# A change to a kernel

A Trainium2 kernel in Tile for eight cores. Each change is traced through the code before it is run; then its result is given, and at the end why.

## The inputs

From the reference program:

~~~python
D_MODEL = 1024
BATCH = 1
SEQ = 1024
DEPTH = 1
CHUNK = 64
EPS = 1e-6
SSM_HEADS = 16
SSM_HEAD_DIM = 64
SSM_D_INNER = SSM_HEADS * SSM_HEAD_DIM
SSM_GROUPS = 2
SSM_STATE = 128
SSM_CONV = 4
SSM_XBC = SSM_D_INNER + 2 * SSM_GROUPS * SSM_STATE
GDN_HEADS = 8
GDN_DK = 128
GDN_DV = 128
GDN_KEY = GDN_HEADS * GDN_DK
GDN_VAL = GDN_HEADS * GDN_DV
GDN_CONV = 4
GDN_QKV = 2 * GDN_KEY + GDN_VAL
D_FF = 4 * D_MODEL
FFN_CONV = 3
PLE_DIM = 256
IN_SIZES = (SSM_D_INNER, SSM_XBC, SSM_HEADS, GDN_QKV, GDN_VAL, GDN_HEADS, GDN_HEADS, 2 * D_MODEL)
IN_SPLITS = tuple(sum(IN_SIZES[:j + 1]) for j in range(len(IN_SIZES) - 1))
D_IN = sum(IN_SIZES)
kernel_name = 'hybrid_ssd_deltanet_parallel_gated_block'
~~~

The reference program's inputs, by name, type and shape, before any split over the cores:

~~~text
x: bfloat16 [1, 1024, 1024]
p: bfloat16 [1, 1, 1024, 256]
g_mix_pre: bfloat16 [1, 1024]
w_in: bfloat16 [1, 1024, 8736]
conv_ssm_w: bfloat16 [1, 4, 1536]
conv_ssm_b: bfloat16 [1, 1536]
ssm_dt_bias: bfloat16 [1, 16]
ssm_a_log: bfloat16 [1, 16]
ssm_d: bfloat16 [1, 16]
ssm_norm_g: bfloat16 [1, 1024]
conv_gdn_w: bfloat16 [1, 4, 3072]
gdn_dt_bias: bfloat16 [1, 8]
gdn_a_log: bfloat16 [1, 8]
gdn_norm_g: bfloat16 [1, 128]
w_br_ssm: bfloat16 [1, 1024, 1024]
w_br_gdn: bfloat16 [1, 1024, 1024]
w_out: bfloat16 [1, 1024, 1024]
g_mix_post: bfloat16 [1, 1024]
g_ffn_pre: bfloat16 [1, 1024]
w_ffn_gate: bfloat16 [1, 1024, 4096]
w_ffn_up: bfloat16 [1, 1024, 4096]
conv_ffn_w: bfloat16 [1, 3, 4096]
conv_ffn_b: bfloat16 [1, 4096]
w_ffn_down: bfloat16 [1, 4096, 1024]
g_ffn_post: bfloat16 [1, 1024]
w_ple_gate: bfloat16 [1, 1024, 1024]
w_ple_proj: bfloat16 [1, 256, 1024]
g_ple_post: bfloat16 [1, 1024]
~~~

## The kernel

This version passes the check below.

~~~python
import contextlib
import numpy as np
import ml_dtypes
import concourse.bass as bass
from concourse import mybir
from concourse.kernels.custom_comms.mesh import (
    tile_mesh_allgather_device,
    tile_mesh_alltoall_device,
)
F = mybir.ActivationFunctionType
ALU = mybir.AluOpType
BF = mybir.dt.bfloat16
F32 = mybir.dt.float32
G8 = [list(range(8))]
P = 128
S = 1024
D = 1024
HW = 130
EPS = 1e-6
NEG = -1e30
LNEXP = "natural_log_exp_and_others"
def input_shard_spec():
    ax = ("core_a", "core_b", "hbm")
    return {"x": (None, ax, None), "p": (None, None, ax, None)}
def _consts():
    i = np.arange(128)[:, None]
    j = np.arange(128)[None, :]
    mats = [
        (i == j) * 1.0,
        np.ones((128, 128)),
        (i <= j) * 1.0,
        np.where(j >= i, 0.0, NEG),
        np.where(j > i, 0.0, NEG),
    ]
    for b in (1, 2, 4, 8, 16, 32, 64):
        low = (i // (2 * b) == j // (2 * b)) & (i % (2 * b) >= b) & (j % (2 * b) < b)
        mats.append((i == j) * 1.0 - low * 1.0)
    low = (i // 2 == j // 2) & (j % 2 >= 1) & (i % 2 < 1)
    mats.append((i == j) * 1.0 - low * 1.0)
    sel = ((i % 16) == np.arange(16)[None, :]) * 1.0
    mats.append(sel)
    return np.concatenate(mats, axis=1).astype(ml_dtypes.bfloat16)
def _bc(ap, n, axis):
    shape = list(ap.shape)
    a = ap.unsqueeze(axis)
    shape.insert(axis, n)
    return a.to_broadcast(shape)
def kernel(tc, ins, outs):
    nc = tc.nc
    out = outs[0]
    x_d = ins["x"][0]
    w_in = ins["w_in"][0]
    gpid = nc.gpsimd.partition_id()
    ggrp = gpid // 4
    tpid = nc.tensor.partition_id()
    tq = tpid % 4
    ACT = mybir.EngineType.Activation
    DVE = mybir.EngineType.DVE
    NOSYNC = mybir.DependencyInfo(mybir.DependencyClass.NoSync, mybir.DependencyReason.DATA)
    cdram = nc.inline_tensor(_consts(), name="kconsts")
    fl = np.ones((8, 2), dtype=np.float32)
    fl[0, 0] = 0.0
    fl[0, 1] = fl[4, 1] = 0.0
    flag_d = nc.inline_tensor(fl, name="kflag")
    es = contextlib.ExitStack()
    big = es.enter_context(tc.sbuf_pool(name="big", bufs=1))
    ps = es.enter_context(tc.psum_pool(name="ps", bufs=1))
    def size(shape, dt):
        n = 2 if dt == BF else 4
        for s in shape[1:]:
            n *= s
        return (n + 31) // 32 * 32
    def at(name, shape, dt, off):
        return big.tile(shape, dt, name=name, offset=off)
    class Region:
        def __init__(self, start):
            self.o = start
        def __call__(self, name, shape, dt):
            o = self.o
            self.o += size(shape, dt)
            return at(name, shape, dt, o)
    NB = {"pj": 2, "m": 3, "f": 3}
    def bank(tag="m", shape=None, dt=F32):
        return ps.tile(shape or [P, 512], dt, name=f"ps_{tag}", tag=tag, bufs=NB[tag])
    v, s_, t_, g_ = nc.vector, nc.scalar, nc.tensor, nc.gpsimd
    def after(insts, target, reason):
        for x in insts if isinstance(insts, list) else [insts]:
            tc.add_manual_dep(
                x.ins, target.ins.name,
                mybir.DependencyInfo(mybir.DependencyClass.Sync, mybir.DependencyReason.DATA),
                reason=reason,
            )
    rp = Region(0)
    cst = rp("cst", [P, 13 * 128 + 16], BF)
    ident = cst[:, 0:128]
    ones = cst[:, 128:256]
    ucum = cst[:, 256:384]
    negi = cst[:, 384:512]
    negs = cst[:, 512:640]
    dmask = [cst[:, 640 + 128 * k:768 + 128 * k] for k in range(7)]
    dmask1t = cst[:, 640 + 128 * 7:640 + 128 * 8]
    sel = cst[0:32, 13 * 128:13 * 128 + 16]
    prg = rp("prg", [8, 128], BF)
    prA = rp("prA", [28, 128], BF)
    prB = rp("prB", [64, 128], BF)
    pr2 = rp("pr2", [96, 128], BF)
    gT = rp("gT", [P, 8], F32)
    pTA = rp("pTA", [P, 28], F32)
    pTB = rp("pTB", [P, 64], F32)
    cwT = rp("cwT", [P, 96], F32)
    scal = rp("scal", [P, 8], BF)
    flagt = rp("flagt", [P, 2], F32)
    epst = rp("epst", [P, 1], F32)
    ones1 = rp("ones1", [P, 1], F32)
    scr = rp("scr", [P, 8], F32)
    uf = rp("uf", [P, 128], F32)
    onesf = rp("onesf", [P, 128], F32)
    recvy = rp("recvy", [P, 8, HW], BF)
    recvg = rp("recvg", [P, 8, HW], BF)
    recvm = rp("recvm", [P, 8, 2 * HW], BF)
    xT = rp("xT", [P, 8, HW], BF)
    ysn = rp("ysn", [P, 8, HW], BF)
    sqb = rp("sqb", [P, 8, HW], BF)
    xrow = rp("xrow", [P, 1024], BF)
    stat = rp("stat", [P, 4 * HW], F32)
    prow = rp("prow", [P, 256], BF)
    pT = rp("pT", [P, 2, 128], BF)
    ppr = rp("ppr", [P, 1024], BF)
    cols = rp("cols", [P, 416], F32)
    dD = rp("dD", [P, 128], BF)
    dgx = rp("dgx", [P, 2, 128], BF)
    vts = rp("vts", [32, 128], BF)
    vtg = rp("vtg", [32, 128], BF)
    vhl = rp("vhl", [P, 2, 16], BF)
    vhl2 = rp("vhl2", [P, 2, 16], BF)
    wsm = rp("wsm", [P, 8, 4], BF)
    sendy = rp("sendy", [P, 8, HW], BF)
    sendg = rp("sendg", [P, 8, HW], BF)
    sendm = rp("sendm", [P, 8, 2 * HW], BF)
    rp2 = Region(rp.o)
    rp.o += 1056
    wb_off = rp.o
    wbs = rp("wbs", [P, 8, 1024], BF)
    wbg = rp("wbg", [P, 8, 1024], BF)
    wpp = at("wpp", [P, 2, 1024], BF, wb_off + 24576)
    gple = at("gple", [P, 1024], BF, wb_off + 28672)
    def tiles(r, dct):
        return [r(n, sh, BF) for n, sh in dct]
    CH = [P, 8, 128]
    a_off = rp.o
    ra = Region(a_off)
    Wt = {}
    for nm in ("k", "q", "v", "xs", "B", "C"):
        Wt[nm] = ra("W" + nm, CH, BF)
    dg = ra("dg", [P, 12, 128], BF)
    wo = at("wo", [P, 8, 1024], BF, a_off)
    b_off = a_off + 16384
    rb = Region(b_off)
    hT = [rb(f"hT{i}", [P, 8, 512], BF) for i in range(2)]
    for nm in ("z", "gate", "mg0", "mg1"):
        Wt[nm] = rb("W" + nm, CH, BF)
    c_off = rb.o
    rc = Region(c_off)
    TT, Fm, X, XT, E1, E2, Eq = tiles(rc, [(n, CH) for n in ("TT", "Fm", "X", "XT", "E1", "E2", "Eq")])
    kT, qT, vT = tiles(rc, [(n, [P, S]) for n in ("kT", "qT", "vT")])
    vk = rc("vk", [P, 8, 256], BF)
    ksq = at("ksq", [P, S], BF, c_off + 2048)
    qsq = at("qsq", [P, S], BF, c_off + 4096)
    g_off = rc.o
    rg = Region(g_off)
    accs = [at(f"acc{i}", [P, 1024], F32, g_off + 4096 * i) for i in range(2)]
    uw = rg("uw", [P, 8, 256], BF)
    Qe, MT, St, kd, qkT, qdT = tiles(rg, [(n, CH) for n in ("Qe", "MT", "St", "kd", "qkT", "qdT")])
    gs = rg("gs", [P, S], BF)
    osq = [rg(f"osq{i}", [P, 512], BF) for i in range(2)]
    orl = [rg(f"orl{i}", [P, 512], F32) for i in range(2)]
    d_off = rg.o
    rd = Region(d_off)
    Ea = tiles(rd, [("Ea0", CH), ("Ea1", CH)])
    Lh = tiles(rd, [("Lh0", CH), ("Lh1", CH)])
    BT, CT = tiles(rd, [("BT", [P, S]), ("CT", [P, S])])
    Brow, xdt, xdd = tiles(rd, [(n, CH) for n in ("Brow", "xdt", "xdd")])
    Mh = tiles(rd, [("Mh0", CH), ("Mh1", CH)])
    prev = rd("prev", CH, BF)
    assert rd.o == d_off + 24576
    xsT, zs = tiles(rd, [("xsT", [P, S]), ("zs", [P, S])])
    Ch = tiles(rd, [("Ch0", CH), ("Ch1", CH)])
    mr = [rd(f"mr{i}", [P, 512], BF) for i in range(2)]
    pads = [rd(f"pad{i}", [P, 3 + 1024], BF) for i in range(3)]
    osg = [at(f"osg{i}", [P, 512], F32, rd.o - 6240 + 2048 * i) for i in range(2)]
    end_all = rd.o
    assert end_all <= 212800, end_all
    padq = at("padq", [P, 2, 260], BF, rd.o - 4160)
    bcs = rp2("bcs", [P, 528], BF)
    bcr = at("bcr", [P, 8, 528], BF, d_off + 12288)
    xsr = at("xsr", CH, BF, rd.o - 6240 - 2048)
    mine = [at(f"mine{i}", [P, 512], BF, d_off + 1024 * i) for i in range(2)]
    xn = at("xn", [P, 1024], BF, d_off + 2048)
    re = Region(d_off + 24576)
    x1 = re("x1", [P, 8, HW], F32)
    tmpa = re("tmpa", [P, 8, HW], F32)
    mixT = re("mixT", [P, 8, HW], BF)
    h2 = re("h2", [P, 8, HW], BF)
    assert re.o <= 212800, re.o
    def wload(nm, off, cnt, dst=None):
        dst = Wt[nm][:] if dst is None else dst
        return nc.sync.dma_start(out=dst, in_=w_in[:, bass.ds(off, cnt)].rearrange("(k p) f -> p k f", p=128))
    s_.dma_start(out=xrow[:], in_=x_d[:, :])
    nc.sync.dma_start(out=cst[:, 0:128], in_=cdram[:, 0:128])
    g_.dma_start(out=prg[:], in_=ins["g_mix_pre"][0, :].rearrange("(r c) -> r c", c=128))
    nc.sync.dma_start(out=cst[:, 128:], in_=cdram[:, 128:])
    pid = nc.sync.partition_id()
    grp = pid // 4
    offs = {
        "k": pid * 128 + 3600, "v": pid * 128 + 4624, "q": pid * 128 + 2576,
        "xs": pid * 128 + 1024, "B": grp * 128 + 2048, "C": grp * 128 + 2304,
        "gate": pid * 128 + 5648, "z": pid * 128, "mg0": pid * 128 + 6688, "mg1": pid * 128 + 7712,
    }
    v.memset(epst[:], EPS)
    v.memset(ones1[:], 1.0)
    for p_ in pads:
        v.memset(p_[:, 0:3], 0.0)
    s_.preload_act_table_set(LNEXP)
    wload("k", offs["k"], 128)
    wload(None, pid + 6672, 1, wsm[:, :, 0:1])
    wload(None, pid + 6680, 1, wsm[:, :, 1:2])
    wload(None, pid * 2 + 2560, 2, wsm[:, :, 2:4])
    wload("q", offs["q"], 128)
    nc.sync.dma_start(out=scal[:, 0:2], in_=ins["ssm_dt_bias"][0, bass.ds(pid * 2, 2)].partition_broadcast(P))
    nc.sync.dma_start(out=scal[:, 2:4], in_=ins["ssm_a_log"][0, bass.ds(pid * 2, 2)].partition_broadcast(P))
    nc.sync.dma_start(out=scal[:, 6:7], in_=ins["gdn_dt_bias"][0, bass.ds(pid, 1)].partition_broadcast(P))
    nc.sync.dma_start(out=scal[:, 7:8], in_=ins["gdn_a_log"][0, bass.ds(pid, 1)].partition_broadcast(P))
    nc.sync.dma_start(out=scal[:, 4:6], in_=ins["ssm_d"][0, bass.ds(pid * 2, 2)].partition_broadcast(P))
    cg = ins["conv_gdn_w"][0]
    cs = ins["conv_ssm_w"][0]
    cb = ins["conv_ssm_b"]
    for a, o in ((1, 1024), (0, 0), (2, 2048)):
        g_.dma_start(out=prA[4 * a:4 * a + 4, :], in_=cg[:, bass.ds(gpid * 128 + o, 128)])
    g_.dma_start(out=prA[12:16, :], in_=cs[:, bass.ds(gpid * 128, 128)])
    g_.dma_start(out=prA[16:20, :], in_=cs[:, bass.ds(ggrp * 128 + 1024, 128)])
    g_.dma_start(out=prA[20:24, :], in_=cs[:, bass.ds(ggrp * 128 + 1280, 128)])
    nc.sync.dma_start(out=prA[24:25, :], in_=cb[0:1, bass.ds(pid * 128, 128)])
    nc.sync.dma_start(out=prA[25:26, :], in_=cb[0:1, bass.ds(grp * 128 + 1024, 128)])
    nc.sync.dma_start(out=prA[26:27, :], in_=cb[0:1, bass.ds(grp * 128 + 1280, 128)])
    nc.sync.dma_start(out=prA[27:28, :], in_=ins["gdn_norm_g"][0:1, :])
    late = []
    late.append(wload("v", offs["v"], 128))
    for nm in ("xs", "B", "C", "z", "gate", "mg0", "mg1"):
        late.append(wload(nm, offs[nm], 128))
    late.append(nc.sync.dma_start(out=flagt[:], in_=flag_d[bass.ds(pid, 1), :].to_broadcast([P, 2])))
    r8 = lambda nme: ins[nme][0, :].rearrange("(r c) -> r c", c=128)
    for o, nme, n in ((0, "g_mix_post", 8), (8, "g_ffn_pre", 8), (16, "g_ffn_post", 8), (24, "ssm_norm_g", 8), (32, "conv_ffn_b", 32)):
        late.append(nc.sync.dma_start(out=prB[o:o + n, :], in_=r8(nme)))
    late.append(nc.sync.dma_start(out=pr2[:], in_=ins["conv_ffn_w"][0].rearrange("t (r c) -> (t r) c", c=128)))
    late.append(nc.sync.dma_start(out=prow[:], in_=ins["p"][0, 0, :, :]))
    for dst, nme in ((wbs, "w_br_ssm"), (wbg, "w_br_gdn")):
        late.append(nc.sync.dma_start(out=dst[:], in_=ins[nme][0].rearrange("(k p) f -> p k f", p=128)))
    C = {}
    co = [0]
    def col(name, n):
        o = co[0]
        co[0] += n
        C[name] = cols[:, o:o + n]
        return C[name]
    def rsq(dst, src, scale):
        s_.activation(dst, src, F.Ln, scale=scale, bias=epst[:])
        s_.activation(dst, dst, F.Exp, scale=-0.5)
    man = contextlib.ExitStack()
    man.enter_context(tc.manual_schedule(engines={ACT}))
    ss = col("ss", 1)
    rs = col("rs", 1)
    s_.activation(xn[:], xrow[:], F.Square, accum_out=ss)
    rsq(rs, ss, 1.0 / D)
    pg_ = bank("m", [P, 8], BF)
    t_.transpose(pg_[:], prg[:], ident[0:8, 0:8])
    v.tensor_copy(gT[:], pg_[:])
    v.tensor_scalar(dgx[:, 0, :], ident, rs, None, ALU.mult)
    v.scalar_tensor_tensor(dgx[:, 1, :], ident, rs, dgx[:, 0, :], ALU.mult, ALU.subtract)
    for i in range(2):
        pt = bank("f", [P, 4, 128], F32)
        for k in range(4):
            kk = i * 4 + k
            for d in range(2):
                t_.matmul(pt[:, k, :], xrow[:, kk * 128:(kk + 1) * 128], dgx[:, d, :], start=k == 0 and d == 0, stop=d == 1, skip_group_check=True)
        m3 = mine[i][:].rearrange("p (k t) -> p k t", k=4)
        if i == 0:
            v.tensor_tensor(m3, pt[:], _bc(gT[:, 0:4], 128, 2), ALU.mult)
        else:
            for k in range(4):
                lastev = s_.activation(m3[:, k, :], pt[:, k, :], F.Copy, scale=gT[:, 4 + k:5 + k])
        tile_mesh_allgather_device(tc, hT[i][:], mine[i][:], "R p f -> S p R f", replica_groups=G8)
    hk = [hT[k // 4][:].rearrange("p r (k t) -> p r k t", k=4)[:, :, k % 4, :] for k in range(8)]
    v.tensor_copy(uf[:], ucum)
    v.memset(onesf[:], 1.0)
    pt = bank("f", [P, 8, 128], BF)
    for k in range(8):
        ti = t_.transpose(pt[:, k, :], xrow[:, k * 128:(k + 1) * 128], ident)
        if k == 0:
            after(ti, lastev, "gather first")
    v.tensor_copy(xT[:, :, 2:HW], pt[:])
    pp = bank("f", [P, 28], BF)
    t_.transpose(pp[:], prA[:], ident[0:28, 0:28])
    v.tensor_copy(pTA[:], pp[:])
    def prc(i):
        return pTA[:, i:i + 1]
    for j in range(12):
        g_.tensor_scalar(dg[:, j, :], ident, prc(12 + j), None, ALU.mult)
    def proj(nm, hf, evac):
        pt = bank("pj", [P, 4, 128], F32)
        for k in range(8):
            i = t_.matmul(pt[:], Wt[nm][:, k, :], hk[k][:, hf * 4:(hf + 1) * 4, :], start=k == 0, stop=k == 7)
        evac(pt[:].rearrange("p r t -> p (r t)"), hf)
        return i
    def pad_ev(pad):
        def ev(pt, hf):
            s_.copy(pad[:, 3 + hf * 512:3 + (hf + 1) * 512], pt)
        return ev
    def conv_v(pad, acc, wbase, lo=0, n=1024):
        a = acc[:, lo:lo + n]
        i = v.tensor_scalar(a, pad[:, lo:lo + n], prc(wbase), None, ALU.mult)
        for j in range(1, 4):
            v.scalar_tensor_tensor(a, pad[:, lo + j:lo + j + n], prc(wbase + j), a, ALU.mult, ALU.add)
        return i
    def conv_t(pad, d0, dst, hf, bias):
        pt = bank("f")
        for j in range(4):
            t_.matmul(pt[:], dg[:, d0 + j, :], pad[:, j + hf * 512:j + hf * 512 + 512], start=j == 0, stop=j == 3)
        s_.activation(dst[:, hf * 512:(hf + 1) * 512], pt[:], F.Silu, bias=prc(bias))
    def c8(g2):
        return slice(g2 * 4, g2 * 4 + 4)
    def tl(c):
        return slice(c * 128, (c + 1) * 128)
    def h3(a, g2):
        return a[:, g2 * 512:(g2 + 1) * 512].rearrange("p (c f) -> p c f", c=4)
    def vrow(dst, hl, src):
        v.tensor_copy(hl[:, 0, :].rearrange("p (c f) -> p c f", f=2), src)
        v.tensor_tensor(hl[:, 1, :].rearrange("p (c f) -> p c f", f=2), src, hl[:, 0, :].rearrange("p (c f) -> p c f", f=2), ALU.subtract)
        pt = bank("m", [32, 128], BF)
        t_.transpose(pt[:], hl[:].rearrange("p a b -> p (a b)"), ident)
        return v.tensor_copy(dst[:], pt[:])
    def rowa(vt, f, g2, raw, tag):
        pt = bank(tag, [P, 4, 128], F32)
        for c in range(4):
            j = (g2 * 4 + c) * 2 + f
            t_.matmul(pt[:, c, :], sel[:, j:j + 1].to_broadcast([32, 128]), vt[:], start=c == 0, stop=raw is not None, skip_group_check=True)
        if raw is not None:
            s_.activation(raw[:, c8(g2), :], pt[:], F.Exp)
        return pt
    def rowm(pt, g2, mask, dst, bias):
        t_.matmul(pt[:], ident, _bc(mask, 4, 1), start=False, stop=True, skip_group_check=True)
        for c in range(4):
            cc = g2 * 4 + c
            s_.activation(dst[:, cc, :], pt[:, c, :], F.Exp, bias=bias(cc))
    first = proj("k", 0, pad_ev(pads[0]))
    after(late, first, "bulk loads behind the gather")
    proj("k", 1, pad_ev(pads[0]))
    conv_v(pads[0], accs[0], 4)
    pcol = bank("f", [P, 8, 4], F32)
    for t in range(8):
        for k in range(8):
            t_.matmul(pcol[:, t, :], hk[k][:, t, :], wsm[:, k, :], start=k == 0, stop=k == 7)
    x4 = col("x4", 32).rearrange("p (c f) -> p c f", f=4)
    dtb = col("dtb", 3)
    v.tensor_copy(dtb[:, 0:1], scal[:, 6:7])
    v.tensor_copy(dtb[:, 1:3], scal[:, 0:2])
    v.tensor_scalar(x4[:, :, 0:1], pcol[:, :, 0:1], -1.0, None, ALU.mult)
    v.tensor_tensor(x4[:, :, 1:4], pcol[:, :, 1:4], _bc(dtb, 8, 1), ALU.add)
    ax = col("ax", 32).rearrange("p (c f) -> p c f", f=4)
    v.scalar_tensor_tensor(ax[:], x4[:], -1.0, x4[:], ALU.mult, ALU.min)
    coef = col("coef", 3)
    s_.activation(coef[:, 0:1], scal[:, 7:8], F.Exp)
    s_.activation(coef[:, 1:3], scal[:, 2:4], F.Exp)
    v.tensor_scalar(coef[:], coef[:], -1.0, None, ALU.mult)
    s_.activation(ax[:], ax[:], F.Exp)
    s_.activation(ax[:], ax[:], F.Ln, bias=ones1[:])
    sp = col("sp", 32).rearrange("p (c f) -> p c f", f=4)
    v.scalar_tensor_tensor(sp[:], x4[:], 0.0, ax[:], ALU.max, ALU.add)
    vals = col("vals", 24).rearrange("p (c f) -> p c f", f=3)
    v.tensor_tensor(vals[:], sp[:, :, 1:4], _bc(coef, 8, 1), ALU.mult)
    pcum = bank("f", [P, 48], F32)
    vflat = vals.rearrange("p c f -> p (c f)")
    t_.matmul(pcum[:, 0:24], uf[:], vflat, start=True, stop=True)
    t_.matmul(pcum[:, 24:48], onesf[:], vflat, start=True, stop=True)
    cum = col("cum", 24).rearrange("p (c f) -> p c f", f=3)
    last = col("last", 24).rearrange("p (c f) -> p c f", f=3)
    v.tensor_copy(cum[:], pcum[:, 0:24].rearrange("p (c f) -> p c f", f=3))
    v.tensor_copy(last[:], pcum[:, 24:48].rearrange("p (c f) -> p c f", f=3))
    nac = col("nac", 16).rearrange("p (c f) -> p c f", f=2)
    v.tensor_scalar(nac[:], cum[:, :, 1:3], -1.0, None, ALU.mult)
    vrow(vts, vhl, cum[:, :, 1:3])
    for hf in range(2):
        proj("q", hf, pad_ev(pads[1]))
    conv_v(pads[1], accs[1], 0)
    for hf in range(2):
        proj("v", hf, pad_ev(pads[2]))
    s_.activation(kT[:], accs[0][:], F.Silu)
    v.tensor_tensor(ksq[:], kT[:], kT[:], ALU.mult)
    s_.activation(qT[:], accs[1][:], F.Silu)
    v.tensor_tensor(qsq[:], qT[:], qT[:], ALU.mult)
    pn = bank("m", [P, 16], F32)
    for t in range(8):
        t_.matmul(pn[:, t:t + 1], ksq[:, tl(t)], ones[:, 0:1], start=True, stop=True)
    for t in range(8):
        t_.matmul(pn[:, 8 + t:9 + t], qsq[:, tl(t)], ones[:, 0:1], start=True, stop=True)
    s_.preload_act_table_set(LNEXP)
    lnr = col("lnr", 16)
    s_.activation(lnr[:], pn[:], F.Ln, bias=epst[:])
    v.tensor_scalar(lnr[:], lnr[:], -0.5, None, ALU.mult)
    lnrk = lnr[:, 0:8]
    lnrq = lnr[:, 8:16]
    gc = cum[:, :, 0]
    V = col("V", 16).rearrange("p (c f) -> p c f", f=2)
    bias1 = col("bias1", 8)
    t1 = col("t1", 8)
    lnb = col("lnb", 8)
    v.tensor_scalar(lnb[:], sp[:, :, 0], -1.0, None, ALU.mult)
    v.tensor_tensor(t1[:], gc, lnb[:], ALU.add)
    v.tensor_tensor(V[:, :, 0], t1[:], lnrk, ALU.add)
    v.scalar_tensor_tensor(V[:, :, 1], lnrq, -0.5 * float(np.log(128.0)), gc, ALU.add, ALU.add)
    v.tensor_tensor(bias1[:], lnrk, gc, ALU.subtract)
    vlast = vrow(vtg, vhl2, V[:])
    ex = col("ex", 8 * 7)
    b8 = lambda i, n=1: ex[:, 8 * i:8 * (i + n)]
    v.tensor_copy(b8(0), lnb[:])
    v.tensor_copy(b8(1), V[:, :, 0])
    v.tensor_tensor(b8(2), bias1[:], last[:, :, 0], ALU.add)
    v.tensor_copy(ex[:, 24:40].rearrange("p (c f) -> p c f", f=2), last[:, :, 1:3])
    v.tensor_tensor(ex[:, 40:56].rearrange("p (c f) -> p c f", f=2), last[:, :, 1:3], cum[:, :, 1:3], ALU.subtract)
    dl = col("dl", 8)
    exo = col("exo", 56)
    units = [(vts, h, g2, Ea[h], Lh[h], lambda cc, h=h: nac[:, cc, h:h + 1]) for h in range(2) for g2 in range(2)]
    units += [(vtg, 1, g2, Eq, E2, lambda cc: C["bias1"][:, cc:cc + 1]) for g2 in range(2)]
    live = []
    def unit(i):
        vt, f, g2, raw, dst, bias = units[i]
        live.append(rowa(vt, f, g2, raw, "f"))
    def unit_end(i):
        vt, f, g2, raw, dst, bias = units[i]
        rowm(live[i], g2, negi, dst, bias)
    unit(0)
    unit(1)
    proj("xs", 0, pad_ev(pads[0]))
    proj("xs", 1, pad_ev(pads[0]))
    pts = [rowa(vtg, 0, g2, None, "m") for g2 in range(2)]
    for g2 in range(2):
        rowm(pts[g2], g2, negs, E1, lambda cc: bias1[:, cc:cc + 1])
    s_.activation(exo[:], ex[:], F.Exp)
    s_.activation(dl[:], last[:, :, 0], F.Exp)
    beta = exo[:, 0:8]
    kbes = exo[:, 8:16]
    kds = exo[:, 16:24]
    decl = exo[:, 24:40].rearrange("p (c f) -> p c f", f=2)
    v.tensor_scalar(kbes, kbes, -1.0, None, ALU.mult)
    dts = sp[:, :, 2:4]
    xds = col("xds", 16).rearrange("p (c f) -> p c f", f=2)
    v.tensor_tensor(xds[:], dts, exo[:, 40:56].rearrange("p (c f) -> p c f", f=2), ALU.mult)
    for g2 in range(2):
        pt = bank("m", [P, 4, 128], F32)
        for c in range(4):
            t_.matmul(pt[:, c, :], kT[:, tl(g2 * 4 + c)], kT[:, tl(g2 * 4 + c)], start=True, stop=True)
        v.tensor_tensor(TT[:, c8(g2), :], pt[:], E1[:, c8(g2), :], ALU.mult)
        v.tensor_tensor(TT[:, c8(g2), :], TT[:, c8(g2), :], _bc(ident, 4, 1), ALU.add)
    for g2 in range(2):
        pt = bank("m", [P, 4, 128], F32)
        for c in range(4):
            t_.matmul(pt[:, c, :], TT[:, g2 * 4 + c, :], ident, start=True, stop=True)
        v.tensor_tensor(X[:, c8(g2), :], pt[:], _bc(dmask[0], 4, 1), ALU.mult)
        v.tensor_tensor(XT[:, c8(g2), :], TT[:, c8(g2), :], _bc(dmask1t, 4, 1), ALU.mult)
    cv = conv_v(pads[2], accs[0], 8, 0, 512)
    tc.add_manual_dep(cv.ins, vlast.ins.name, NOSYNC, reason="chain first")
    cv = conv_v(pads[2], accs[0], 8, 512, 512)
    tc.add_manual_dep(cv.ins, vlast.ins.name, NOSYNC, reason="chain first")
    unit_end(0)
    unit_end(1)
    unit(2)
    unit(3)
    def qk_stage(g2):
        pt = bank("f", [P, 4, 128], F32)
        for c in range(4):
            t_.matmul(pt[:, c, :], kT[:, tl(g2 * 4 + c)], qT[:, tl(g2 * 4 + c)], start=True, stop=True)
        v.tensor_tensor(qkT[:, c8(g2), :], pt[:], E2[:, c8(g2), :], ALU.mult)
        g_.tensor_tensor(qdT[:, c8(g2), :], h3(qT, g2), Eq[:, c8(g2), :], ALU.mult)
    def rows_stage(g2):
        pk = bank("f", [P, 4, 128], BF)
        pv = bank("f", [P, 4, 128], BF)
        for c in range(4):
            t_.transpose(pk[:, c, :], kT[:, tl(g2 * 4 + c)], ident)
            t_.transpose(pv[:, c, :], vT[:, tl(g2 * 4 + c)], ident)
        bsl = lambda a: _bc(a[:, c8(g2)], 128, 2)
        v.tensor_tensor(vk[:, c8(g2), 0:128], pv[:], bsl(beta), ALU.mult)
        v.tensor_tensor(vk[:, c8(g2), 128:256], pk[:], bsl(kbes), ALU.mult)
        v.tensor_tensor(kd[:, c8(g2), :], pk[:], bsl(kds), ALU.mult)
    def level(lv):
        fs = []
        for g2 in range(2):
            pt = bank("m", [P, 4, 128], F32)
            for c in range(4):
                t_.matmul(pt[:, c, :], TT[:, g2 * 4 + c, :], X[:, g2 * 4 + c, :], start=True, stop=True)
            v.tensor_tensor(Fm[:, c8(g2), :], pt[:], _bc(dmask[lv], 4, 1), ALU.mult)
        for g2 in range(2):
            if lv < 6:
                px = bank("m", [P, 4, 128], F32)
                for c in range(4):
                    t_.matmul(px[:, c, :], XT[:, g2 * 4 + c, :], Fm[:, g2 * 4 + c, :], start=True, stop=True)
                s_.copy(X[:, c8(g2), :], px[:])
            px2 = bank("m", [P, 4, 128], F32)
            for c in range(4):
                t_.matmul(px2[:, c, :], Fm[:, g2 * 4 + c, :], XT[:, g2 * 4 + c, :], start=True, stop=True)
            if g2 == 0:
                s_.copy(XT[:, c8(g2), :], px2[:])
            else:
                v.tensor_copy(XT[:, c8(g2), :], px2[:])
    def silu_ev(dst):
        def ev(pt, hf):
            s_.activation(dst[:, hf * 512:(hf + 1) * 512], pt, F.Silu)
        return ev
    pq_ = []
    for i, nm in enumerate(("B", "C")):
        pt = bank("pj", [P, 260], F32)
        for k in range(8):
            t_.matmul(pt[:, 4:260].rearrange("p (r t) -> p r t", r=2), Wt[nm][:, k, :], hk[k][:, bass.ds(tq * 2, 2), :], start=k == 0, stop=k == 7, skip_group_check=True)
            t_.matmul(pt[:, 1:4].unsqueeze(1), Wt[nm][:, k, :], hk[k][:, bass.ds((tq * 2 + 7) % 8, 1), 125:128], start=False, stop=k == 7, skip_group_check=True)
        s_.copy(padq[:, i, 1:260], pt[:, 1:260])
        v.tensor_scalar(padq[:, i, 1:4], padq[:, i, 1:4], flagt[:, 1:2], None, ALU.mult)
    level(1)
    unit_end(2)
    unit_end(3)
    unit(4)
    level(2)
    unit(5)
    unit_end(4)
    level(3)
    unit_end(5)
    qk_stage(0)
    qk_stage(1)
    level(4)
    s_.activation(vT[:, 0:512], accs[0][:, 0:512], F.Silu)
    s_.activation(vT[:, 512:1024], accs[0][:, 512:1024], F.Silu)
    for i in range(2):
        pt = bank("f")
        for j in range(4):
            t_.matmul(pt[:, 0:256], dg[:, 4 + 4 * i + j, :], padq[:, i, 1 + j:257 + j], start=j == 0, stop=j == 3)
        s_.activation(bcs[:, 256 * i:256 * i + 256], pt[:, 0:256], F.Silu, bias=prc(25 + i))
    v.tensor_copy(bcs[:, 512:528].rearrange("p (k t) -> p k t", k=8), xT[:, :, 128:130])
    tile_mesh_allgather_device(tc, bcr[:], bcs[:], "R p f -> S p R f", replica_groups=G8)
    proj("gate", 0, silu_ev(gs))
    level(5)
    rows_stage(0)
    rows_stage(1)
    proj("gate", 1, silu_ev(gs))
    level(6)
    conv_t(pads[0], 0, xsT, 0, 24)
    conv_t(pads[0], 0, xsT, 1, 24)
    for i, dst in enumerate((BT, CT)):
        g_.tensor_copy(dst[:].rearrange("p (r t) -> p r t", r=4), bcr[:, bass.ds(ggrp * 4, 4), 256 * i:256 * i + 256])
    g_.tensor_copy(xT[:, :, 0:2].unsqueeze(1), bcr[:, bass.ds((gpid + 7) % 8, 1), 512:528].rearrange("p r (k t) -> p r k t", k=8))
    for g4 in range(4):
        pu = bank("m", [P, 2, 256], F32)
        for c in range(2):
            cc = g4 * 2 + c
            t_.matmul(pu[:, c, :], XT[:, cc, :], vk[:, cc, :], start=True, stop=True)
        s_.copy(uw[:, g4 * 2:g4 * 2 + 2, :], pu[:])
    for g2 in range(2):
        pm = bank("m", [P, 4, 128], F32)
        pw = bank("m", [P, 4, 128], F32)
        for c in range(4):
            cc = g2 * 4 + c
            t_.matmul(pm[:, c, :], uw[:, cc, 128:256], kd[:, cc, :], start=True, stop=True)
            t_.matmul(pw[:, c, :], uw[:, cc, 128:256], qkT[:, cc, :], start=True, stop=True)
        for c in range(4):
            cc = g2 * 4 + c
            v.scalar_tensor_tensor(MT[:, cc, :], ident, dl[:, cc:cc + 1], pm[:, c, :], ALU.mult, ALU.add)
        v.tensor_tensor(Qe[:, c8(g2), :], qdT[:, c8(g2), :], pw[:], ALU.add)
    proj("z", 0, silu_ev(zs))
    proj("z", 1, silu_ev(zs))
    pots = []
    for cc in range(8):
        if cc < 7:
            psc = bank("m", [P, 128], F32)
            t_.matmul(psc[:], kd[:, cc, :], uw[:, cc, 0:128], start=True, stop=cc == 0)
            if cc > 0:
                t_.matmul(psc[:], MT[:, cc, :], St[:, cc, :], start=False, stop=True)
            v.tensor_copy(St[:, cc + 1, :], psc[:])
        if cc % 4 == 0:
            pot = bank("m", [P, 4, 128], F32)
            pots.append(pot)
        t_.matmul(pot[:, cc % 4, :], uw[:, cc, 0:128], qkT[:, cc, :], start=True, stop=cc == 0)
        if cc > 0:
            t_.matmul(pot[:, cc % 4, :], St[:, cc, :], Qe[:, cc, :], start=False, stop=True)
    g_.memset(sendy[:, 0, 0:2], 0.0)
    g_.memset(sendg[:, 0, 0:2], 0.0)
    sm = sendm[:].rearrange("p c (a f) -> p c a f", a=2)
    g_.memset(sm[:, 0, :, 0:2], 0.0)
    def mg_ev(i):
        def ev(pt, hf):
            s_.activation(mr[hf][:], pt, F.Tanh, scale=0.5)
            v.tensor_scalar(sm[:, c8(hf), i, 2:HW], mr[hf][:].rearrange("p (c f) -> p c f", c=4), 0.5, 0.5, ALU.mult, ALU.add)
        return ev
    v.tensor_scalar(dD[:, 0:64], ident[:, 0:64], scal[:, 4:5], None, ALU.mult)
    v.tensor_scalar(dD[:, 64:128], ident[:, 64:128], scal[:, 5:6], None, ALU.mult)
    v4 = lambda a: a.rearrange("p c (h f) -> p c h f", h=2)
    for h in range(2):
        for g2 in range(2):
            g_.tensor_tensor(Ch[h][:, c8(g2), :], h3(CT, g2), Ea[h][:, c8(g2), :], ALU.mult)
    for g2 in range(2):
        px = bank("f", [P, 4, 128], BF)
        pb = bank("f", [P, 4, 128], BF)
        for c in range(4):
            t_.transpose(px[:, c, :], xsT[:, tl(g2 * 4 + c)], ident)
            t_.transpose(pb[:, c, :], BT[:, tl(g2 * 4 + c)], ident)
        s_.copy(Brow[:, c8(g2), :], pb[:])
        s_.copy(xsr[:, c8(g2), :], px[:])
        for dst, sc in ((xdd, xds), (xdt, dts)):
            g_.tensor_tensor(v4(dst[:, c8(g2), :]), v4(xsr[:, c8(g2), :]), _bc(sc[:, c8(g2), :], 64, 3), ALU.mult)
    g_.memset(prev[:, 0, :], 0.0)
    for g2 in range(2):
        pt = bank("f", [P, 4, 128], F32)
        for c in range(4):
            t_.matmul(pt[:, c, :], BT[:, tl(g2 * 4 + c)], CT[:, tl(g2 * 4 + c)], start=True, stop=True)
        for h in range(2):
            v.tensor_tensor(Mh[h][:, c8(g2), :], pt[:], Lh[h][:, c8(g2), :], ALU.mult)
    for g2 in range(2):
        pst = bank("f", [P, 4, 128], F32)
        for c in range(4):
            cc = g2 * 4 + c
            if cc < 7:
                t_.matmul(pst[:, c, :], Brow[:, cc, :], xdd[:, cc, :], start=True, stop=True)
        for c in range(4):
            cc = g2 * 4 + c
            if cc < 7:
                for h in range(2):
                    hs = slice(64 * h, 64 * h + 64)
                    v.scalar_tensor_tensor(prev[:, cc + 1, hs], prev[:, cc, hs], decl[:, cc, h:h + 1], pst[:, c, hs], ALU.mult, ALU.add)
    for i in range(2):
        for hf in range(2):
            proj(f"mg{i}", hf, mg_ev(i))
    v.tensor_copy(sm[:, 1:8, :, 0:2], sm[:, 0:7, :, 128:130])
    for g2 in range(2):
        py = bank("f", [P, 4, 128], F32)
        t_.matmul(py[:], dD[:], xsT[:, g2 * 512:(g2 + 1) * 512], start=True, stop=False, skip_group_check=True)
        for c in range(4):
            cc = g2 * 4 + c
            for h in range(2):
                hs = slice(64 * h, 64 * h + 64)
                t_.matmul(py[hs, c, :], xdt[:, cc, hs], Mh[h][:, cc, :], start=False, stop=cc == 0, skip_group_check=True)
                if cc > 0:
                    t_.matmul(py[hs, c, :], prev[:, cc, hs], Ch[h][:, cc, :], start=False, stop=True, skip_group_check=True)
        v.tensor_tensor(sendy[:, c8(g2), 2:HW], py[:], h3(zs, g2), ALU.mult)
    v.tensor_copy(sendy[:, 1:8, 0:2], sendy[:, 0:7, 128:130])
    tile_mesh_alltoall_device(tc, recvy[:], sendy[:], replica_groups=G8)
    tile_mesh_alltoall_device(tc, recvm[:], sendm[:], replica_groups=G8)
    s_.preload_act_table_set(LNEXP)
    for g2 in range(2):
        s_.activation(osq[g2][:], pots[g2][:], F.Square)
        pss = bank("m")
        t_.matmul(pss[:], ones, osq[g2][:], start=True, stop=True)
        s_.activation(orl[g2][:], pss[:], F.Ln, scale=1.0 / 128, bias=epst[:])
        s_.activation(orl[g2][:], orl[g2][:], F.Exp, scale=-0.5)
        v.tensor_tensor(osg[g2][:].rearrange("p (c f) -> p c f", c=4), pots[g2][:], h3(gs, g2), ALU.mult)
        v.scalar_tensor_tensor(sendg[:, c8(g2), 2:HW], osg[g2][:].rearrange("p (c f) -> p c f", c=4), prc(27), orl[g2][:].rearrange("p (c f) -> p c f", c=4), ALU.mult, ALU.mult)
    v.tensor_copy(sendg[:, 1:8, 0:2], sendg[:, 0:7, 128:130])
    tile_mesh_alltoall_device(tc, recvg[:], sendg[:], replica_groups=G8)
    man.close()
    nc.sync.dma_start(out=wo[:], in_=ins["w_out"][0].rearrange("(k p) f -> p k f", p=128))
    slots = [c_off, g_off, d_off, b_off, wb_off]
    ngr = 8
    gw = []
    for g in range(ngr):
        o = slots[g % len(slots)]
        wg = at(f"wg{g}", [P, 8, 512], BF, o)
        wu = at(f"wu{g}", [P, 8, 512], BF, o + 8192)
        wd = at(f"wd{g}", [P, 4, 1024], BF, o + 16384)
        gw.append((wg, wu, wd))
    wpg = at("wpg", [P, 8, 1024], BF, b_off)
    def load_group(g):
        wg, wu, wd = gw[g]
        cs_ = slice(g * 512, (g + 1) * 512)
        return [
            nc.sync.dma_start(out=wg[:], in_=ins["w_ffn_gate"][0][:, cs_].rearrange("(k p) f -> p k f", p=128)),
            nc.sync.dma_start(out=wu[:], in_=ins["w_ffn_up"][0][:, cs_].rearrange("(k p) f -> p k f", p=128)),
            nc.sync.dma_start(out=wd[:], in_=ins["w_ffn_down"][0][cs_, :].rearrange("(k p) f -> p k f", p=128)),
        ]
    touch = g_.tensor_copy(scr[:, 0:1], recvg[:, 0, 0:1])
    load_group(0)
    load_group(1)
    late = load_group(2)
    late.append(nc.sync.dma_start(out=wpp[:], in_=ins["w_ple_proj"][0].rearrange("(k p) f -> p k f", p=128)))
    late.append(nc.sync.dma_start(out=gple[:], in_=ins["g_ple_post"][0, :].partition_broadcast(P)))
    late += load_group(3) + load_group(4)
    after(late, touch, "bulk loads behind the exchange")
    pp = bank("m", [P, 64], BF)
    t_.transpose(pp[:], prB[:], ident[0:64, 0:64])
    v.tensor_copy(pTB[:], pp[:])
    pp = bank("m", [P, 96], BF)
    t_.transpose(pp[:], pr2[:], ident[0:96, 0:96])
    v.tensor_copy(cwT[:], pp[:])
    def prb(i):
        return pTB[:, i:i + 1]
    alt = [0]
    def bk(shape=None, dt=F32):
        alt[0] += 1
        return bank("mf"[alt[0] % 2], shape, dt)
    rm = recvm[:].rearrange("p c (a f) -> p c a f", a=2)
    s_.activation(sqb[:], recvy[:], F.Square)
    rgt = stat[:, 0:2 * HW].rearrange("p (a f) -> p a f", a=2)
    pgs = bank("pj", [P, 2, HW])
    for gi in range(2):
        for k in range(4):
            t_.matmul(pgs[:, gi, :], ones, sqb[:, gi * 4 + k, :], start=k == 0, stop=k == 3)
    rsq(rgt, pgs[:], 1.0 / 512)
    for k in range(8):
        v.scalar_tensor_tensor(ysn[:, k, :], recvy[:, k, :], prb(24 + k), rgt[:, k // 4, :], ALU.mult, ALU.mult)
    def tmm(w, rhs, post):
        for m0 in range(0, 8, 3):
            mm = min(3, 8 - m0)
            pt = bk([P, 3, HW])
            for mi in range(mm):
                for k in range(8):
                    t_.matmul(pt[:, mi, :], w[:, k, (m0 + mi) * 128:(m0 + mi + 1) * 128], rhs[:, k, :], start=k == 0, stop=k == 7)
            post(pt, m0, mm)
    def post_s(pt, m0, mm):
        v.tensor_tensor(x1[:, m0:m0 + mm, :], pt[:, 0:mm, :], rm[:, m0:m0 + mm, 0, :], ALU.mult)
    def post_g(pt, m0, mm):
        v.tensor_tensor(tmpa[:, m0:m0 + mm, :], pt[:, 0:mm, :], rm[:, m0:m0 + mm, 1, :], ALU.mult)
        v.tensor_tensor(mixT[:, m0:m0 + mm, :], tmpa[:, m0:m0 + mm, :], x1[:, m0:m0 + mm, :], ALU.add)
    def post_o(pt, m0, mm):
        s_.activation(sqb[:, m0:m0 + mm, :], pt[:, 0:mm, :], F.Square)
        v.tensor_tensor(tmpa[:, m0:m0 + mm, :], pt[:, 0:mm, :], _bc(pTB[:, m0:m0 + mm], HW, 2), ALU.mult)
    tmm(wbs, ysn, post_s)
    tmm(wbg, recvg, post_g)
    tmm(wo, mixT, post_o)
    def norm_rows(dst, n):
        pn_ = bank("pj", [P, HW])
        for k in range(8):
            t_.matmul(pn_[:, 0:n], ones, sqb[:, k, 0:n], start=k == 0, stop=k == 7)
        rsq(dst, pn_[:, 0:n], 1.0 / D)
    rs1 = stat[:, 2 * HW:3 * HW]
    rs2 = stat[:, 3 * HW:4 * HW]
    rs3 = stat[:, 0:128]
    rsf = stat[:, 128:136]
    norm_rows(rs1, HW)
    for eng, a, b in ((v, 0, 3), (g_, 6, 8), (v, 3, 6)):
        hs = slice(a, b)
        eng.tensor_tensor(tmpa[:, hs, :], tmpa[:, hs, :], _bc(rs1, b - a, 1), ALU.mult)
        eng.tensor_tensor(x1[:, hs, :], tmpa[:, hs, :], xT[:, hs, :], ALU.add)
        s_.activation(sqb[:, hs, :], x1[:, hs, :], F.Square)
    norm_rows(rs2, HW)
    for hf in range(2):
        hs = slice(4 * hf, 4 * hf + 4)
        v.tensor_tensor(tmpa[:, hs, :], x1[:, hs, :], _bc(pTB[:, 8 + 4 * hf:12 + 4 * hf], HW, 2), ALU.mult)
    for hf in range(2):
        hs = slice(4 * hf, 4 * hf + 4)
        v.tensor_tensor(h2[:, hs, :], tmpa[:, hs, :], _bc(rs2, 4, 1), ALU.mult)
        v.tensor_scalar(h2[:, hs, 0:2], h2[:, hs, 0:2], flagt[:, 0:1], None, ALU.mult)
    cts = [tmpa[:, i, 0:128] for i in range(4)]
    gls = [ysn[:, i, 0:128] for i in range(4)]
    acts = [mixT[:, i, 0:128] for i in range(8)]
    pd = [bank("pj", [P, 4, 128], F32) for _ in range(2)]
    pend = []
    def down(j, act):
        wd = gw[j // 4][2]
        for m in range(8):
            t_.matmul(pd[m // 4][:, m % 4, :], wd[:, j % 4, m * 128:(m + 1) * 128], act, start=(j == 0 and m % 4 == 0), stop=j == 31, skip_group_check=True)
    man = contextlib.ExitStack()
    man.enter_context(tc.manual_schedule(engines={ACT}))
    glu = []
    def act_part(j, pu):
        ct, gl, act = cts[j % 4], gls[j % 4], acts[j % 8]
        s_.activation(gl, ct, F.Gelu_apprx_tanh)
        v.tensor_tensor(act, pu[:], gl, ALU.mult)
        pend.append((j, act))
        if len(pend) > 1:
            down(*pend.pop(0))
    for j in range(32):
        ng = len(slots) + j // 4 - 1
        if j % 4 == 0 and j > 0 and ng < 8:
            load_group(ng)
        if j == 16:
            nc.sync.dma_start(out=wpg[:], in_=ins["w_ple_gate"][0].rearrange("(k p) f -> p k f", p=128))
        wg, wu, wd = gw[j // 4]
        jc = slice((j % 4) * 128, (j % 4 + 1) * 128)
        pg = bank("m", [P, HW], F32)
        for k in range(8):
            t_.matmul(pg[:], wg[:, k, jc], h2[:, k, :], start=k == 0, stop=k == 7)
        pu = bank("f", [P, 128], F32)
        for k in range(8):
            t_.matmul(pu[:], wu[:, k, jc], h2[:, k, 2:HW], start=k == 0, stop=k == 7)
        ct = cts[j % 4]
        cw = lambda tap: cwT[:, tap * 32 + j:tap * 32 + j + 1]
        s_.activation(ct, pg[:, 2:HW], F.Identity, scale=cw(2), bias=prb(32 + j))
        v.scalar_tensor_tensor(ct, pg[:, 1:HW - 1], cw(1), ct, ALU.mult, ALU.add)
        v.scalar_tensor_tensor(ct, pg[:, 0:HW - 2], cw(0), ct, ALU.mult, ALU.add)
        glu.append((j, pu))
        if len(glu) > 1:
            act_part(*glu.pop(0))
    act_part(*glu.pop(0))
    while pend:
        down(*pend.pop(0))
    x2b = h2
    s_.preload_act_table_set(LNEXP)
    s_.activation(sqb[:, 0:4, 0:128], pd[0][:], F.Square)
    s_.activation(sqb[:, 4:8, 0:128], pd[1][:], F.Square)
    pn_ = bk([P, 128])
    for k in range(8):
        t_.matmul(pn_[:], ones, sqb[:, k, 0:128], start=k == 0, stop=k == 7)
    rsq(rs3, pn_[:], 1.0 / D)
    pt = bk([P, 2, 128], BF)
    for k in range(2):
        t_.transpose(pt[:, k, :], prow[:, k * 128:(k + 1) * 128], ident)
    s_.copy(pT[:], pt[:])
    for hf in range(2):
        pq = bk()
        for k in range(2):
            t_.matmul(pq[:], pT[:, k, :], wpp[:, k, hf * 512:(hf + 1) * 512], start=k == 0, stop=k == 1)
        s_.copy(ppr[:, hf * 512:(hf + 1) * 512], pq[:])
    with tc.manual_schedule(engines={DVE}):
        for hf in range(2):
            hs = slice(4 * hf, 4 * hf + 4)
            v.tensor_tensor(tmpa[:, hs, 0:128], pd[hf][:], _bc(pTB[:, 16 + 4 * hf:20 + 4 * hf], 128, 2), ALU.mult)
        for eng, a, b in ((v, 0, 3), (g_, 6, 8), (v, 3, 6)):
            hs = slice(a, b)
            eng.tensor_tensor(tmpa[:, hs, 0:128], tmpa[:, hs, 0:128], _bc(rs3, b - a, 1), ALU.mult)
            eng.tensor_tensor(x2b[:, hs, 2:HW], tmpa[:, hs, 0:128], x1[:, hs, 2:HW], ALU.add)
        erow = tmpa[:].rearrange("p a b -> p (a b)")[:, 0:1024]
        eg = x1[:].rearrange("p a b -> p (a b)")[:, 0:1024]
        sg = sqb[:].rearrange("p a b -> p (a b)")[:, 0:1024]
        pqs = [bk() for _ in range(2)]
        for kh in range(2):
            for hf in range(2):
                for k in range(kh * 4, kh * 4 + 4):
                    t_.matmul(pqs[hf][:], x2b[:, k, 2:HW], wpg[:, k, hf * 512:(hf + 1) * 512], start=k == 0, stop=k == 7)
        px = bk([P, 8, 128], BF)
        for k in range(8):
            t_.transpose(px[:, k, :], x2b[:, k, 2:HW], ident)
        H0, H1 = slice(0, 512), slice(512, 1024)
        s_.activation(sg[:, H0], pqs[0][:], F.Sigmoid)
        v.tensor_tensor(erow[:, H0], sg[:, H0], ppr[:, H0], ALU.mult)
        s_.activation(sg[:, H1], pqs[1][:], F.Sigmoid)
        s_.activation(sg[:, H0], erow[:, H0], F.Square, accum_out=rsf[:, 0:1])
        s_.preload_act_table_set(LNEXP)
        v.tensor_tensor(erow[:, H1], sg[:, H1], ppr[:, H1], ALU.mult)
        v.scalar_tensor_tensor(sg[:, H1], erow[:, H1], 1.0, erow[:, H1], ALU.mult, ALU.mult, accum_out=rsf[:, 1:2])
        v.tensor_tensor(rsf[:, 2:3], rsf[:, 0:1], rsf[:, 1:2], ALU.add)
        rsq(rsf[:, 3:4], rsf[:, 2:3], 1.0 / D)
        for hs in (H0, H1):
            v.tensor_tensor(eg[:, hs], erow[:, hs], gple[:, hs], ALU.mult)
    man.close()
    pxf = px[:].rearrange("p a b -> p (a b)")
    npc = 2
    w = 1024 // npc
    for i in range(npc):
        hs = slice(i * w, (i + 1) * w)
        fo = at(f"fo{i}", [P, w], BF, slots[0] + i * w * 2)
        v.scalar_tensor_tensor(fo[:], eg[:, hs], rsf[:, 3:4], pxf[:, hs], ALU.mult, ALU.add)
        ev = at(f"ev{i}", [P, 8, w], BF, slots[0] + 2048 + i * 8 * w * 2)
        tile_mesh_allgather_device(tc, ev[:], fo[:], "R p f -> S p R f", replica_groups=G8)
        nc.sync.dma_start(out=out[0].rearrange("(r p) f -> p r f", p=128)[:, :, hs], in_=ev[:])
    es.close()
~~~

## The check

Each version is built for the chip and then run in the instruction-level simulator with its race detector on. The run must end, and the outputs must be finite and agree with the reference within bounds. A version can fail by a data race, a semaphore race, a deadlock, NaN or inf, wrong values, a read of memory that it has not written, or a refusal by the build. The simulator fills memory that was never written with NaN and refuses most reads of bytes that still belong to an earlier tile. Tile gives a tile its slot at its first write; tiles of one tag take their slots in the order in which the code first writes them, while other ready work may be reordered; a deadlock over slots is found when the kernel is built.

## Change 1, to the kernel above

~~~diff
--- before.py
+++ after.py
@@ -3,6 +3,8 @@
 import ml_dtypes
 import concourse.bass as bass
 from concourse import mybir
+from concourse.libnrt import PhysicalAddress
+from concourse.replica_groups import get_dma_mask_from_physical, logical_to_physical_core_id
 from concourse.kernels.custom_comms.mesh import (
     tile_mesh_allgather_device,
     tile_mesh_alltoall_device,
@@ -846,13 +848,26 @@
             v.tensor_tensor(eg[:, hs], erow[:, hs], gple[:, hs], ALU.mult)
     man.close()
     pxf = px[:].rearrange("p a b -> p (a b)")
-    npc = 2
-    w = 1024 // npc
-    for i in range(npc):
+    w = 512
+    fos, evs = [], []
+    for i in range(2):
+        fos.append(at(f"fo{i}", [P, w], BF, slots[0] + i * w * 2))
+        evs.append(at(f"ev{i}", [P, 8, w], BF, slots[0] + 2048 + i * 8 * w * 2))
         hs = slice(i * w, (i + 1) * w)
-        fo = at(f"fo{i}", [P, w], BF, slots[0] + i * w * 2)
-        v.scalar_tensor_tensor(fo[:], eg[:, hs], rsf[:, 3:4], pxf[:, hs], ALU.mult, ALU.add)
-        ev = at(f"ev{i}", [P, 8, w], BF, slots[0] + 2048 + i * 8 * w * 2)
-        tile_mesh_allgather_device(tc, ev[:], fo[:], "R p f -> S p R f", replica_groups=G8)
-        nc.sync.dma_start(out=out[0].rearrange("(r p) f -> p r f", p=128)[:, :, hs], in_=ev[:])
+        v.scalar_tensor_tensor(fos[i][:], eg[:, hs], rsf[:, 3:4], pxf[:, hs], ALU.mult, ALU.add)
+    with tc.collective(replica_groups=G8, shared_outs=[e[:] for e in evs], sems=2) as cc:
+        for arm in tc.SwitchCoreId([mybir.EngineType.Pool]):
+            r = arm.logical % 8
+            roots = [logical_to_physical_core_id(arm.logical - r + q, arm.node_id_4) for q in range(8)]
+            root = PhysicalAddress.from_phys(roots[0], node_id=arm.node_id_4)
+            mask = get_dma_mask_from_physical(arm.pa.phys, root.phys)
+            for i in range(2):
+                cc.remote_dma(evs[i][:, r, :], fos[i][:], remote_sem=cc.sems[i], pid=root.pnc, routing_id=root.rid, dma_engine_mask=mask)
+            if r == 0:
+                total = sum(get_dma_mask_from_physical(q, root.phys).bit_count() for q in roots)
+                for i in range(2):
+                    cc.wait_inc(cc.sems[i], total, acquire=[evs[i][:]])
+    for i in range(2):
+        hs = slice(i * w, (i + 1) * w)
+        nc.sync.dma_start(out=out[0].rearrange("(r p) f -> p r f", p=128)[:, :, hs], in_=evs[i][:])
     es.close()
~~~

### Trace

1. Hunks in order.
   - Hunk 1 imports `PhysicalAddress`, `get_dma_mask_from_physical` and `logical_to_physical_core_id`.
   - Hunk 2 fixes `w = 512` and places `fo0`, `fo1`, `ev0`, `ev1` at the former offsets. It writes both `fos` first.
   - It replaces two calls of `tile_mesh_allgather_device` by one `tc.collective` with two semaphores and a `SwitchCoreId` on Pool. Each core sends two remote DMAs to one root.
   - Only the arm with `r == 0` waits. Two output DMAs on the SP queue follow, outside the switch.

2. Space and offsets. `fo0` covers `slots[0]` bytes 0 to 1023 and `fo1` covers 1024 to 2047. `ev0` takes 8·512·2 = 8192 bytes from 2048 to 10239, and `ev1` takes 10240 to 18431. The old values were `i * w * 2` and `2048 + i * 8 * w * 2` with `w = 1024 // 2 = 512`, so they are identical. A group slot spans 24576 bytes (`wg` 8192, `wu` 8192, `wd` 8192). Everything stays inside it, and the four ranges are disjoint.

3. Who held those bytes before? `slots[0]` is `c_off`. Groups use `slots[g % 5]`, so group 0 and then group 5 lie there. Group 5's `wg5` covers 0 to 8191, `wu5` 8192 to 16383 and `wd5` 16384 to 24575. `ev0` and `ev1` therefore cover parts of all three. Group 5 is read for the last time by the matmuls of j = 20 to 23 and the `down` calls for those j, long before the tail. Does the local write of `fos` meet live data? No: `fos` lie in `wg5`, whose readers are `t_.matmul(pg[:], wg[:, k, jc], ...)`, and the tile dependency orders the first write after them.

4. Operands of the two new VectorE writes. `eg[:, hs]` is in SBUF, `pxf[:, hs]` is in PSUM, and `rsf[:, 3:4]` is a pointer scalar. That makes one PSUM tensor input, as before. `pxf` is bf16 with 8·128 columns, 2048 bytes, one bank. Both halves are now written before any transfer, and nothing overwrites `px` between them. The values in `fos` are right.

5. The sends, by hand. For logical core 0, `r = 0`, and `roots[q]` is the physical id of logical `0 - 0 + q`, so `roots[0]` is core 0. For logical core 3, `r = 3`, `arm.logical - r + q` is again q, and the root is core 0. For logical core 7, `r = 7` with the same root. Each executes `cc.remote_dma(evs[i][:, r, :], fos[i][:], ..., pid=root.pnc, routing_id=root.rid, ...)`. So core 0's `ev` receives rows 0 to 7, all `[P, 512]`, with source and destination shapes equal. Every destination row is distinct, so no two senders overlap.

6. Semaphore count on the root. There are two semaphores, one for each i, so the two transfers of a sender do not fill each other's count. For i = 0 the root waits for `total = sum(get_dma_mask_from_physical(q, root.phys).bit_count() for q in roots)`. Each sender's mask is `get_dma_mask_from_physical(arm.pa.phys, root.phys)`. If a transfer adds one per engine in its mask, the sum over eight senders equals `total`. The argument q comes from `logical_to_physical_core_id`, against `arm.pa.phys` on the sender, which should be the same number. How the helper credits the increments is not printed, so the count is plausible but not proven. The Trainium skill, under "DMA: Bandwidth & Descriptors", describes the semaphore as counting engines that finish independently, with data landed only at the full count. Waiting for the full sum follows that.

7. Could a sender write into core 0's `ev` before core 0 has finished with group 5? The declaration `shared_outs=[e[:] for e in evs]` names the destinations. The readiness exchange lies inside `tc.collective`, whose lines are not printed. Nothing visible contradicts it.

8. The seven other cores. What writes their own `evs`? The old block called the allgather with `"R p f -> S p R f"`, which filled `ev` on every core. In the new block every `remote_dma` has `pid=root.pnc`, and `root` is built from `roots[0]` in all eight arms. For core 3, the only operations that write through `evs` are its sends, and these land in core 0's SBUF. No `remote_dma` targets core 3, and there is no local copy into its `evs`. The number of writes to `ev0` on core 3 is zero, likewise on cores 1, 2, 4, 5, 6 and 7.

9. Who reads them? After the switch, `nc.sync.dma_start(out=out[0]...[:, :, hs], in_=evs[i][:])` stands in a plain Python loop with no test of `r`. Core 3 issues both DMAs and reads all of `ev0`, 8192 bytes per partition, and all of `ev1`. Does any wait or guard close this? The only `cc.wait_inc(..., acquire=[evs[i][:]])` is under `if r == 0:`, and a wait would not supply data anyway. `shared_outs` may make the tile count as written for slot allocation, but it moves no bytes.

10. What those bytes are. By step 3 they last belonged to `wg5`, `wu5` and `wd5`. So on core 3 the read takes bytes of an earlier tile, or NaN if the claim of `ev` clears them. The check refuses the former. If it were let through, core 3's `out` would hold FFN weights, wrong against the reference. If only core 0's output were compared, the bad reads would still be executed by the seven others.

11. The send side. `fos[i]` is not written again, so a late source read is harmless. On the root, the output DMAs depend on `evs` through the acquire, and both halves are complete by then. Core 0 itself produces the right output.

12. Ranking. The certain fault is the read of `evs` on seven cores, which no core writes there and which happens on every schedule. Less certain are the helper's count and its acceptance of a wait in one arm only, neither of which is visible. Wrong values or NaN in `out` would be the later form of the same fault. The forecast is a refused read of unwritten or stale bytes at the output DMA on a non-root core. The remaining chance of a pass rests on a check that looks at core 0 alone and treats `shared_outs` as written everywhere.

Verdict before the run: it reads memory that it has not written, or goes out of bounds (chance of passing: 14 in 100).

### Result

The version read memory that it had not written, or went out of bounds.

~~~text
concourse.bass_interp.WorkerFailure: Worker process crashed during simulation: 2 (exit code 1), 3 (exit code 1), 4 (exit code 1), 5 (exit code 1), 6 (exit code 1), 7 (exit code 1), 8 (exit code 1)
Worker 2 raised RuntimeError: Attempt to read data for sbuf tensor ev0_2732 (id: 149) accessed memory that's potentially conflicting with
- wg5_1341 (line 76, id: 138)
- wu5_1342 (line 76, id: 139)
(The ot
~~~

## Trying a fix

Steps 8 to 10 found this. Workers 2 to 8 are the seven non-root cores; their output DMAs read `ev0_2732`, never written there, over `wg5_1341` and `wu5_1342`. The message is cut. Reading only on the root keeps the one-root gather.

~~~diff
--- before.py
+++ after.py
@@ -868,6 +868,8 @@
                 for i in range(2):
                     cc.wait_inc(cc.sems[i], total, acquire=[evs[i][:]])
-    for i in range(2):
-        hs = slice(i * w, (i + 1) * w)
-        nc.sync.dma_start(out=out[0].rearrange("(r p) f -> p r f", p=128)[:, :, hs], in_=evs[i][:])
+    for arm in tc.SwitchCoreId([mybir.EngineType.Pool]):
+        if arm.logical % 8 == 0:
+            for i in range(2):
+                hs = slice(i * w, (i + 1) * w)
+                g_.dma_start(out=out[0].rearrange("(r p) f -> p r f", p=128)[:, :, hs], in_=evs[i][:])
     es.close()
~~~

Only the core that receives all eight rows now reads `evs`, after the join and its acquired counts; the Pool queue matches the engine of the switch. The main risk is that the check also compares `out` of the seven other cores, which stays unwritten. Smaller risks are arms with no instruction and a wrong mask total, which the first fault may have hidden. Chance of passing: 66 in 100.

The patched version passed the check.

The run confirms that the root's rows and counts suffice once the seven other cores skip the output read; it was not run on a chip. The patch cures the fault and keeps the one-root gather. It gives up `out` on those seven cores, which this kernel no longer writes, and moves the root's stores from the SP queue to Pool. By the rule that a dependent inside an arm waits for that arm's count, the stores could perhaps also stand under `if r == 0:`, after `cc.wait_inc`; this form was not run. That the move to Pool was needed is not proven.

## Why change 1 failed

The rule, from the check, is that, for most reads, a core may read only bytes that it or a sender has written as the present tile; most reads of bytes still belonging to an earlier tile are refused, as the output DMA's was here. In the original kernel, `tile_mesh_allgather_device` filled `ev` on every core before the same output DMA.

The patched version passes although seven cores never write `out`, so the check evidently does not compare their `out`.

On a chip the refused read would merely fetch old weight bytes into an output that is not compared, while the root's data is right, so by the code only the checker objects. A consumer of the other cores' `out` would be badly served by both versions. Not run.

The trace in hindsight. Steps 8 and 9 decided it.

Step 1, "Only the arm with `r == 0` waits", is false. `cc.wait_inc` executes nothing there; it announces a count, and the output DMAs after the join wait for the largest total on every core, the join padding the other arms.

Step 12, "Wrong values or NaN in `out` would be the later form of the same fault", is false for the check: the patched version leaves `out` unwritten on those seven cores and passes.

The message settles step 10's alternative: stale tiles, not NaN. The pass bears out the count and the one-arm announcement that steps 6 and 12 doubted, and shows no fault from the early senders of step 7. Steps 6 and 7 rested on helper lines not printed.

To carry over. When an allgather is replaced by sends to one root, check that each buffer read after the switch has been written on every core that executes the read; a declared count or a `shared_outs` entry supplies no bytes.
